# A change to a kernel

A Trainium2 kernel in raw Bass. Each change is traced through the code before it is run; then its result is given, and at the end why.

## The inputs

From the reference program:

~~~python
D_MODEL = 1024
BATCH = 1
SEQ = 256
DEPTH = 1
NSA_HEADS = 8
NSA_KV_HEADS = 2
NSA_HEAD_DIM = 64
CMP_BLOCK = 32
CMP_STRIDE = 16
CMP_HIDDEN = 256
SEL_BLOCK = 64
SEL_TOPK = 8
WINDOW = 512
Q_BLOCK = 64
FORCE_BONUS = 1e4
GLA_HEADS = 4
GLA_KEY_DIM = 64
GLA_VAL_DIM = 128
GLA_CHUNK = 64
GLA_GATE_RANK = 16
GLA_TAU = 16.0
ROPE_THETA = 500000.0
ROPE_DIM = NSA_HEAD_DIM // 4
N_EXPERTS = 32
TOP_K = 4
D_FF = 1024
SWIGLU_LIMIT = 7.0
SWIGLU_ALPHA = 1.702
EXPERT_BLOCK = 256
EPS = 1e-6
NEG_INF = -1e30
NSA_WIDTH = NSA_HEADS * NSA_HEAD_DIM
NSA_KV_WIDTH = NSA_KV_HEADS * NSA_HEAD_DIM
GLA_KEY_WIDTH = GLA_HEADS * GLA_KEY_DIM
GLA_WIDTH = GLA_HEADS * GLA_VAL_DIM
IN_SIZES = (NSA_WIDTH, NSA_KV_WIDTH, NSA_KV_WIDTH, NSA_KV_WIDTH, NSA_KV_WIDTH, NSA_KV_WIDTH, NSA_KV_WIDTH,
            NSA_HEADS * 3, GLA_KEY_WIDTH, GLA_KEY_WIDTH, GLA_WIDTH, GLA_GATE_RANK, GLA_WIDTH)
IN_WIDTH = sum(IN_SIZES)
kernel_name = 'hybrid_nsa_gla_moe_block'
~~~

The reference program's inputs, by name, type and shape:

~~~text
x: float32 [1, 256, 1024]
positions: int32 [1, 256]
norm1_g: float32 [1, 1024]
w_in: float32 [1, 1024, 2856]
nsa_q_norm_g: float32 [1, 64]
nsa_k_norm_g: float32 [1, 3, 64]
cmp_pos_k: float32 [1, 32, 64]
cmp_w1_k: float32 [1, 2048, 256]
cmp_w2_k: float32 [1, 256, 64]
cmp_pos_v: float32 [1, 32, 64]
cmp_w1_v: float32 [1, 2048, 256]
cmp_w2_v: float32 [1, 256, 64]
gla_w_gate: float32 [1, 16, 256]
gla_b_gate: float32 [1, 256]
gla_norm_g: float32 [1, 128]
w_out: float32 [1, 1024, 1024]
norm2_g: float32 [1, 1024]
w_router: float32 [1, 1024, 32]
b_router: float32 [1, 32]
w_gate_up: float32 [1, 32, 1024, 2048]
b_gate_up: float32 [1, 32, 2048]
w_down: float32 [1, 32, 1024, 1024]
b_down: float32 [1, 32, 1024]
~~~

## The kernel

This version passes the check below. Parts that the changes do not touch are left out, as marked.

~~~python
import math
import numpy as np
import concourse.bass as bass
from concourse import mybir
from contextlib import ExitStack
F32 = mybir.dt.float32
F32R = mybir.dt.float32r
I32 = mybir.dt.int32
ALU = mybir.AluOpType
ACT = mybir.ActivationFunctionType
AX = mybir.AxisListType
P = 128
S, D = 256, 1024
NT = S // P
DK = D // P
DH = 64
HKV, G = 2, 4
HQ = HKV * G
NCMP, CST, CBL = 15, 16, 32
HID = 256
HKO = 32
NCW = HKO + NCMP
GH, DV, CH = 4, 128, 64
GTAU = 16.0
E, TOPK, FF = 32, 4, 1024
CAP = 64
ROUNDS = S // CAP
EPS = 1e-6
NEG = -1e30
SCALE = DH ** -0.5
THETA, RD = 500000.0, 16
LIMIT, ALPHA = 7.0, 1.702
IN_PIECES = [(0, 512), (512, 1024), (1024, 1304), (1304, 1816), (1816, 2328), (2328, 2856)]
NF = len(IN_PIECES) + 4
NSLOT = 6
SLOTW = [max([512] + [b - a for a, b in IN_PIECES[i::NSLOT]]) * DK for i in range(NSLOT)]
PIECES = 6
UP_COLS = [0, FF, 512, FF + 512]
NAT = 2
PAIRS = (DK - NAT) // 2
RING = 6
PROJ = [("q", 0, 512), ("kv", 512, 512), ("w", 1024, 280), ("gqk", 1304, 512), ("gv", 1816, 512),
        ("glr", 2328, 16), ("gr", 2344, 512)]
GROUPS = [(br, ti, h) for br in range(2) for ti in range(NT) for h in range(HKV)]
PROJ_BANKS = [4, 5, 6, 7, 4, 5, 6, 7, 5, 6, 7, 5, 6, 7]
PT_BANKS = (2, 3)
WO_BANKS = (0, 1, 2, 3)
O_BANKS = [(5, 6), (7, 5)]
N_SMALL = 14
N_CONST = 20
FILLER = -3e38
MAGIC = 12582912.0
TWO_PI = (6.28125, 0.0019340515136718750, 2 * math.pi - 6.28125 - 0.0019340515136718750)
PI32 = 3.1415925
def decoder_layer(nc, x, positions, norm1_g, w_in, nsa_q_norm_g, nsa_k_norm_g, cmp_pos_k, cmp_w1_k, cmp_w2_k,
# ... lines 56 to 58 left out
    with ctx:
        place = [(nc.sbuf_base + 31) // 32 * 32]
        def at(name, shape, dt, offset):
            return nc.alloc_sbuf_tensor_at(name, shape, dt, offset=offset)
        def sb(name, shape, dt=F32):
            words = int(np.prod(shape[1:]))
            t = at(name, shape, dt, place[0])
            place[0] += (words * 4 + 31) // 32 * 32
            return t
        stage = [sb(f"stage{i}", [P, SLOTW[i]]) for i in range(NSLOT)]
        ident = sb("ident", [P, P])
        ones = sb("ones", [P, P])
        stack_i = sb("stack_i", [P, CAP])
        iota_i = sb("iota_i", [P, CAP], I32)
        iota_f = sb("iota_f", [P, CAP])
        posm = sb("posm", [P, NT, ROUNDS * E + 2])
        gates4 = sb("gates4", [P, NT, ROUNDS * E + 2])
        bias_t = sb("bias_t", [P, 2 * FF // P, E])
        rounds_f = sb("rounds_f", [P, 4])
        rounds_i = sb("rounds_i", [P, 1], I32)
        token = sb("token", [P, 3])
        shared = place[0]
        wh = sb("wh", [P, RING, 2, 512], F32R)
        wl = sb("wl", [P, RING, 2, 512], F32R)
        xs = sb("xs", [P, DK, 2 * CAP], F32R)
        gu = sb("gu", [P, 2, 512])
        hb = sb("hb", [P, 2, 4, CAP])
        sig = sb("sig", [P, 4, CAP])
        actf = sb("actf", [P, 4, CAP])
        a_hl = sb("a_hl", [P, DK, 2 * CAP], F32R)
        onehot = sb("onehot", [P, NT, CAP], F32R)
        pg = sb("pg", [P, NT, 2, CAP])
        pgt = sb("pgt", [P, S])
        ydn = sb("ydn", [P, D])
        loop_end = place[0]
        place[0] = shared
        xr = sb("xr", [P, NT, D])
        xn_at = place[0]
        xn = sb("xn", [P, NT, D])
        xt_at = place[0]
# ... lines 99 to 113 left out
        kst = sb("kst", [P, 2, S])
        hid_at = place[0]
        hid = sb("hid", [NCW, 2, HID])
        hidt = sb("hidt", [P, 2, 2, NCW])
        pt_at = place[0]
        pt = sb("pt", [P, 2, 2 * G * P])
        loga_at = place[0]
        loga = sb("loga", [P, NT, 256])
        eb = sb("eb", [P, NT, 256])
        en_at = place[0]
        en = sb("en", [P, NT, 256])
        es = sb("es", [P, NT, 256])
        qdt = sb("qdt", [P, 2, S])
        kdt = sb("kdt", [P, 2, S])
        ats = sb("ats", [P, 2, NT, 2, P])
        g12 = sb("g12", [P, 12, DH])
        glag = sb("glag", [P, DV])
        wgate = sb("wgate", [17, 256])
        glrt = sb("glrt", [17, S])
        w2 = sb("w2", [P, 2, 2, DH])
        wrt = sb("wrt", [P, DK, E])
        brt = sb("brt", [P, E])
        cmask = sb("cmask", [P, 256])
        mc01 = sb("mc01", [P, NT, NCMP])
        mcneg = sb("mcneg", [P, NT, NCMP])
        tri = sb("tri", [P, P])
        blk = sb("blk", [P, P])
        stri = sb("stri", [P, P])
        poss = sb("poss", [P, NT], I32)
        invf = sb("invf", [P, RD // 2])
        rope = sb("rope", [P, 5, NT, RD // 2])
        posl = sb("posl", [16, 2, P])
        post = sb("post", [P, 2, 16])
        gk0 = sb("gk0", [NCW, DH])
        kcn = sb("kcn", [NCW, DH])
        kcq = sb("kcq", [NCW, DH])
        vcs = sb("vcs", [NCW, DH])
        kct = sb("kct", [P, NCMP])
        dect = sb("dect", [P, 2, 4])
        st = sb("st", [P, 800])
        assert place[0] <= nc.sbuf_usable_end, (place[0], nc.sbuf_usable_end)
        assert loop_end <= loga_at
        g1b = at("g1b", [P, D], F32, sq_at)
        junk = at("junk", [P, D], F32, qt_at)
        kx = at("kx", [P, 2, HKV, P], F32, xt_at)
        tb = at("tb", [P, 2, 16, NCW], F32, xt_at + 2048)
# ... lines 160 to 162 left out
        ot = at("ot", [P, DK, S], F32, xn_at)
# ... lines 164 to 167 left out
        h2t = at("h2t", [P, DK, S], F32, qt_at)
        gtt = at("gtt", [E, S], F32, kst_at)
        h2 = at("h2", [P, NT, D], F32, gv_at)
        h2s = at("h2s", [P, NT, 2, D], F32R, loga_at)
# ... lines 172 to 176 left out
        osum = rr[:, :, 0:HQ, :]
        go = gqk
        qd, kd, kstate = gqk[:, :, 0:256], en, es
        banks = [ctx.enter_context(nc.psum_tensor(f"bank{i}", [P, 512], F32)) for i in range(8)]
        t_bank, x_bank = banks[6], banks[7]
        st_used = [0]
        def stc(*shape):
            n = int(np.prod(shape))
            v = st[:, st_used[0]:st_used[0] + n]
            st_used[0] += n
            if len(shape) == 2:
                v = v.rearrange("p (a b) -> p a b", b=shape[1])
            if len(shape) == 3:
                v = v.rearrange("p (a b c) -> p a b c", b=shape[1], c=shape[2])
            return v
        ms_x, rs_x, nw_x = stc(NT), stc(NT), stc(NT)
        ms_r, rs_r, nw_r = stc(NT, 12), stc(NT, 12), stc(NT, 12)
        ms_k, rs_k, nw_k = stc(1), stc(1), stc(1)
        ms_g, rs_g, nw_g = stc(NT, GH), stc(NT, GH), stc(NT, GH)
        ms_y, rs_y, nw_y = stc(NT), stc(NT), stc(NT)
# ... lines 197 to 200 left out
        top, msk, gate, lgr = stc(NT, 8), stc(NT, E), stc(NT, E), stc(NT, E)
        gsum, ntop, cnts = stc(NT), stc(NT), stc(E)
        s = {n: ctx.enter_context(nc.semaphore("s_" + n)) for n in (
            "oc_read dec_full "
            "proj_full h_full wo_full x g1 rounds block_full wl yout out const hid g2 pv_full brow small act rope "
            "sin xt_full xt proj kx_full kx post_full post qt_full qt glrt_full glrt z_full absz e1 qr_full qrt "
            "sigh b_full bexp dec esd es ht_full hidt qdt_full qdt kct_full kct u_full sgr csub cexp pct_full pct "
            "pt_full pts nmax pexp ot_full ot h2 h2hi h2t_full h2t bias_full bias ntop gexp gt_full gtt pair_free "
            "wh xfill x_free merged bank_free comb hb sigm actf ahi dve ms_x xn ms_r rn tb qr_ready loga qd "
            "kc_full kcn ms_k at_full ats sta o_full go ms_g glaout cs_full csc pc oc_full osum_c sc_full soft "
            "pv_read osum x1 ms_y h2s rt_full msk gate pos_full t_free loopdve a_hl onehot pg yinit rs_x rs_r "
            "rs_k rs_g rs_y stage0 stage1 stage2 stage3 stage4 stage5 ").split()}
        def split_k(w):
            return w.rearrange("(k p) n -> p k n", p=P)
        def slot(i, width):
            return stage[i % NSLOT][:, 0:DK * width].rearrange("p (k n) -> p k n", k=DK)
        def front_slot(i):
            if i < len(IN_PIECES):
                return slot(i, IN_PIECES[i][1] - IN_PIECES[i][0])
            return slot(i, 512)
        def comp_slot(i):
            return stage[i % NSLOT][:, 0:16 * HID].rearrange("p (k n) -> p k n", k=16)
        def front_arrived(eng, i):
            eng.wait_ge(s[f"stage{i % NSLOT}"], 16 * (i // NSLOT + 1))
        def expert_slot(j):
            return (NF + j) % NSLOT
        def front_loads(j):
            return len(range(expert_slot(j), NF, NSLOT))
        def bc(ap, n):
            return ap.unsqueeze(len(ap.shape)).to_broadcast(list(ap.shape) + [n])
        w_up_v = w_gate_up[0].rearrange("e (k p) n -> p e k n", p=P)
        w_dn_v = w_down[0].rearrange("e (k p) n -> p e k n", p=P)
        def expert_source(e, j):
            if j < 4:
                return w_up_v[:, e, :, UP_COLS[j]:UP_COLS[j] + 512]
            return w_dn_v[:, e, :, 512 * (j - 4):512 * (j - 3)]
        def front_used(eng, i):
            if i < len(IN_PIECES):
                eng.wait_ge(s["proj_full"], NT * (i + 1 + (i == len(IN_PIECES) - 1)))
            elif i < len(IN_PIECES) + 2:
                eng.wait_ge(s["h_full"], i - len(IN_PIECES) + 1)
            else:
                eng.wait_ge(s["wo_full"], NT * (i - len(IN_PIECES) - 1))
        block = ctx.enter_context(nc.Block())
        @block.sync
# ... lines 246 to 280 left out
            def step(ins):
                c[0] += 1
                ins.then_inc(s["const"], 1)
                pool.wait_ge(s["const"], c[0])
            def select(t, compare_op, fill, base, pattern, mult):
                step(nc.gpsimd.affine_select(out=t, in_=t, compare_op=compare_op, fill=fill, base=base,
                                             pattern=pattern, channel_multiplier=mult))
# ... lines 288 to 333 left out
        def _(act):
            n_act = [0]
            def rstd(what, a, r):
                act.wait_ge(s["ms_" + what], 1)
                link(nc.scalar.activation(r, a, ACT.Ln))
                nc.scalar.activation(r, r, ACT.Exp, scale=-0.5).then_inc(s["rs_" + what], 1)
            def link(ins):
                n_act[0] += 1
                ins.then_inc(s["act"], 1)
                act.wait_ge(s["act"], n_act[0])
# ... lines 344 to 349 left out
            def proj_evac(first, end):
                n = 0
                for name, c0, width in PROJ:
                    for ti in range(NT):
                        if first <= n < end:
                            evac_one(n, name, width, ti)
                        n += 1
# ... lines 357 to 374 left out
            def evac_pt(i):
                act.wait_ge(s["pt_full"], i + 1)
                for k in range(GROUPS[i][1] + 1):
                    last = nc.scalar.copy(pt[:, (i + 1) % 2, k * 512:(k + 1) * 512], banks[PT_BANKS[k]][:])
                last.then_inc(s["pts"], 1)
            def exps(i):
                br, ti, h = GROUPS[i]
                keys = P * (ti + 1)
                act.wait_ge(s["nmax"], i + 1)
                for g in range(G):
                    v = pb[:, i % 2, g * keys:(g + 1) * keys]
                    nc.scalar.activation(v, v, ACT.Exp, bias=smax[:, i, g:g + 1], scale=SCALE,
                                         accum_out=sden[:, i, g:g + 1]).then_inc(s["pexp"], 1)
            def hidden(c):
                act.wait_ge(s["h_full"], c + 1)
                nc.scalar.activation(hid[:, c, :], banks[6 + c][0:NCW, 0:HID], ACT.Sigmoid).then_inc(s["sigh"], 1)
# ... lines 391 to 442 left out
            nc.scalar.activation(eb[:], b, ACT.Exp)
            nc.scalar.activation(en[:], b, ACT.Exp, scale=-1.0).then_inc(s["bexp"], 1)
            evac_pt(4)
            exps(5)
            act.wait_ge(s["esd"], 1)
            nc.scalar.activation(es[:], es[:], ACT.Exp).then_inc(s["es"], 1)
            act.wait_ge(s["dec_full"], 1)
            nc.scalar.activation(dect[:], banks[7][:, 0:8].rearrange("p (h c) -> p h c", h=2), ACT.Exp)\
                .then_inc(s["dec"], 1)
            for t, b in ((qdt, banks[5]), (kdt, banks[6])):
                act.wait_ge(s["qdt_full"], 1 if t is qdt else 2)
                nc.scalar.copy(t[:], b[:].rearrange("p (h t) -> p h t", h=2)).then_inc(s["qdt"], 1)
            act.wait_ge(s["ht_full"], 1)
            nc.scalar.copy(hidt[:], banks[7][:, 0:4 * NCW].rearrange("p (c k n) -> p c k n", c=2, k=2))\
# ... lines 457 to 463 left out
            nc.scalar.copy(kct[0:DH, :], banks[7][0:DH, 0:NCMP])
            nc.scalar.copy(kct[DH:P, :], banks[7][0:DH, HKO:NCW]).then_inc(s["kct"], 1)
            evac_pt(7)
            act.wait_ge(s["u_full"], 3)
# ... lines 468 to 470 left out
            for h in range(HKV):
                v = pcs[:, :, :, h * HKO:h * HKO + NCMP]
                nc.scalar.activation(v, v, ACT.Exp, scale=SCALE).then_inc(s["cexp"], 1)
            for ti in range(NT):
                act.wait_ge(s["pct_full"], ti + 1)
                nc.scalar.copy(pt[0:DH, 0, ti * 512:(ti + 1) * 512], banks[PT_BANKS[ti]][0:DH, :]).then_inc(s["pct"], 1)
            for q in range(4):
                act.wait_ge(s["ot_full"], q + 1)
                nc.scalar.copy(ot[:, 2 * q:2 * q + 2, :], banks[4 + q][:].rearrange("p (k t) -> p k t", k=2))\
                    .then_inc(s["ot"], 1)
            rstd("y", ms_y, rs_y)
            for ti in range(NT):
                act.wait_ge(s["h2"], ti + 1)
                nc.scalar.copy(h2s[:, ti, 0, :], h2[:, ti, :]).then_inc(s["h2hi"], 1)
            for q in range(4):
                act.wait_ge(s["h2t_full"], q + 1)
                nc.scalar.copy(h2t[:, 2 * q:2 * q + 2, :], banks[4 + q][:].rearrange("p (k t) -> p k t", k=2))\
                    .then_inc(s["h2t"], 1)
            act.wait_ge(s["bias_full"], 1)
            nc.scalar.copy(bias_t[:], banks[0][:].rearrange("p (k e) -> p k e", e=E)).then_inc(s["bias"], 1)
            act.wait_ge(s["ntop"], 1)
            nc.scalar.activation(gate, lgr, ACT.Exp).then_inc(s["gexp"], 1)
            act.wait_ge(s["gt_full"], 1)
            nc.scalar.copy(gtt[:], banks[4][0:E, 0:S]).then_inc(s["gtt"], 1)
            def split_high(it, j):
                act.wait_ge(s[f"stage{expert_slot(j)}"], it * 16 + 16 * (front_loads(j) + 1))
                for q in range(PAIRS):
                    n = j * PAIRS + q
                    act.wait_ge(s["pair_free"], it * (PIECES * PAIRS) + n + 1)
                    nc.scalar.copy(wh[:, n % RING, :, :], slot(NF + j, 512)[:, 2 * q:2 * q + 2, :])\
                        .then_inc(s["wh"], 1)
            def gather_evac(fill, half):
                act.wait_ge(s["xfill"], fill)
                nc.scalar.copy(xs[:, 4 * half:4 * half + 4, :], x_bank[:].rearrange("p (k n) -> p k n", k=4))\
                    .then_inc(s["x_free"], 1)
            def up_evac(it, n):
                act.wait_ge(s["block_full"], it * PIECES + n + 1)
                act.wait_ge(s["merged"], it * 4 + n + 1)
                nc.scalar.copy(gu[:, n % 2, :], banks[4 + n % 2][:]).then_inc(s["bank_free"], 1)
            def down_evac(it, m):
                act.wait_ge(s["block_full"], it * PIECES + 5 + m)
                act.wait_ge(s["comb"], it + 1)
                nc.scalar.copy(ydn[:, 512 * m:512 * (m + 1)], banks[4 + m][:]).then_inc(s["bank_free"], 1)
            def act_half(it, hf):
                act.wait_ge(s["hb"], it * 2 + hf + 1)
                nc.scalar.activation(sig[:], hb[:, 0, :, :], ACT.Sigmoid, scale=ALPHA).then_inc(s["sigm"], 1)
                act.wait_ge(s["actf"], it * 2 + hf + 1)
                nc.scalar.copy(a_hl[:, 4 * hf:4 * hf + 4, 0:CAP], actf[:]).then_inc(s["ahi"], 1)
            def body(it, last):
                split_high(it, 2)
                up_evac(it, 0)
                split_high(it, 3)
                up_evac(it, 1)
                split_high(it, 4)
                up_evac(it, 2)
                act_half(it, 0)
                split_high(it, 5)
                up_evac(it, 3)
                if not last:
                    gather_evac(it * 3 + 3, 0)
                act_half(it, 1)
                act.wait_ge(s["xfill"], it * 3 + (3 if last else 4))
                nc.scalar.copy(pgt[:], x_bank[:, 0:S]).then_inc(s["x_free"], 1)
                if not last:
                    gather_evac(it * 3 + 5, 1)
                    split_high(it + 1, 0)
                down_evac(it, 0)
                if not last:
                    split_high(it + 1, 1)
                down_evac(it, 1)
            act.wait_ge(s["rounds"], 1)
            last_step = act.value_load(rounds_i[0:1, 0:1], min_val=E - 1, max_val=ROUNDS * E - 1)
            gather_evac(1, 0)
            gather_evac(2, 1)
            split_high(0, 0)
            split_high(0, 1)
# ... lines 547 to 550 left out
        def _(dve):
            n_dve = [0]
            V = nc.vector
            def link(ins):
                n_dve[0] += 1
                ins.then_inc(s["dve"], 1)
                dve.wait_ge(s["dve"], n_dve[0])
            def newton(what, a, r, w):
                dve.wait_ge(s["rs_" + what], 1)
                link(V.tensor_tensor(w, r, r, ALU.mult))
                link(V.tensor_tensor(w, w, a, ALU.mult))
                link(V.tensor_scalar(w, w, -0.5, 1.5, ALU.mult, ALU.add))
                link(V.tensor_tensor(r, r, w, ALU.mult))
            dve.wait_ge(s["x"], 16 * NT)
            for ti in range(NT):
                link(V.tensor_tensor_reduce(out=junk[:], in0=xr[:, ti, :], in1=xr[:, ti, :], scale=1.0, scalar=0.0,
                                            op0=ALU.mult, op1=ALU.add, accum_out=ms_x[:, ti:ti + 1]))
            V.tensor_scalar(ms_x, ms_x, 1.0 / D, EPS, ALU.mult, ALU.add).then_inc(s["ms_x"], 1)
            dve.wait_ge(s["ms_x"], 1)
            newton("x", ms_x, rs_x, nw_x)
            dve.wait_ge(s["g1"], 16)
            for ti in range(NT):
                V.scalar_tensor_tensor(out=xn[:, ti, :], in0=xr[:, ti, :], scalar=rs_x[:, ti:ti + 1], in1=g1b[:],
                                       op0=ALU.mult, op1=ALU.mult).then_inc(s["xn"], 1)
            for i in range(RD // 2):
                last = V.memset(invf[:, i:i + 1], float(np.exp(np.float32(-math.log(THETA)) * np.float32(2 * i) / np.float32(RD))))
# ... lines 577 to 591 left out
            dve.wait_ge(s["proj"], 6)
            dve.wait_ge(s["xn"], NT)
            link(V.tensor_tensor(sq[:], rr[:], rr[:], ALU.mult))
            link(V.tensor_reduce(ms_r, sq[:], AX.X, ALU.add))
            V.tensor_scalar(ms_r, ms_r, 1.0 / DH, EPS, ALU.mult, ALU.add).then_inc(s["ms_r"], 1)
# ... lines 597 to 603 left out
                V.tensor_tensor(rr[:, ti, :, :], rr[:, ti, :, :], g12[:], ALU.mult).then_inc(s["rn"], 1)
# ... lines 605 to 616 left out
                V.tensor_tensor(lo, rtmp[:, 0], rtmp[:, 1], ALU.subtract).then_inc(s["qr_ready"], 1)
                V.tensor_tensor(hi, rtmp[:, 2], rtmp[:, 3], ALU.add).then_inc(s["qr_ready"], 1)
            def silu_hidden(c):
                dve.wait_ge(s["sigh"], c + 1)
                V.tensor_tensor(hid[:, c, :], banks[6 + c][0:NCW, 0:HID], hid[:, c, :], ALU.mult).then_inc(s["hid"], 1)
# ... lines 622 to 636 left out
                V.tensor_scalar(smax[:, i, :], smax[:, i, :], -SCALE, None, ALU.mult).then_inc(s["nmax"], 1)
# ... lines 638 to 646 left out
                    V.tensor_tensor(o, pv, bc(scoef[:, i, :], DH), ALU.mult).then_inc(s["pv_read"], 1)
                else:
                    tmp = otmp[:].rearrange("p (g d) -> p g d", g=G)
                    V.tensor_tensor(tmp, pv, bc(scoef[:, i, :], DH), ALU.mult).then_inc(s["pv_read"], 1)
# ... lines 651 to 675 left out
            V.tensor_scalar(loga[:], loga[:], 1.0 / GTAU, None, ALU.mult).then_inc(s["loga"], 1)
# ... lines 677 to 690 left out
            V.tensor_tensor(kstate[:], gqk[:, :, 256:512], es[:], ALU.mult).then_inc(s["qd"], 1)
# ... lines 692 to 700 left out
            V.tensor_copy(vcs[:], banks[7][0:NCW, DH:2 * DH]).then_inc(s["kcn"], 1)
# ... lines 702 to 787 left out
            for q in range(4):
                m, ti = q // 2, q % 2
                dve.wait_ge(s["wo_full"], q + 1)
                xv = xr[:, ti, 512 * m:512 * (m + 1)]
                V.tensor_tensor(xv, xv, banks[WO_BANKS[q]][:], ALU.add).then_inc(s["x1"], 1)
            dve.wait_ge(s["x1"], 4)
            for ti in range(NT):
                link(V.tensor_tensor_reduce(out=junk[:], in0=xr[:, ti, :], in1=xr[:, ti, :], scale=1.0, scalar=0.0,
                                            op0=ALU.mult, op1=ALU.add, accum_out=ms_y[:, ti:ti + 1]))
            V.tensor_scalar(ms_y, ms_y, 1.0 / D, EPS, ALU.mult, ALU.add).then_inc(s["ms_y"], 1)
            dve.wait_ge(s["ms_y"], 1)
            newton("y", ms_y, rs_y, nw_y)
            dve.wait_ge(s["g2"], 32)
            for ti in range(NT):
                V.scalar_tensor_tensor(out=h2[:, ti, :], in0=xr[:, ti, :], scalar=rs_y[:, ti:ti + 1], in1=g2b[:],
                                       op0=ALU.mult, op1=ALU.mult).then_inc(s["h2"], 1)
            dve.wait_ge(s["h2"], NT)
            for ti in range(NT):
                dve.wait_ge(s["h2hi"], ti + 1)
                V.tensor_tensor(h2s[:, ti, 1, :], h2[:, ti, :], h2s[:, ti, 0, :].bitcast(F32), ALU.subtract)\
                    .then_inc(s["h2s"], 1)
            dve.wait_ge(s["rt_full"], 1)
            V.memset(lg[:, :, E:], FILLER)
            link(V.tensor_tensor(lg[:, :, 0:E], banks[3][:, 0:NT * E].rearrange("p (t e) -> p t e", t=NT),
# ... lines 812 to 814 left out
            link(V.tensor_scalar(ntop, top[:, :, 0], -1.0, None, ALU.mult))
            V.tensor_tensor(lgr, lg[:, :, 0:E], bc(ntop, E), ALU.add).then_inc(s["ntop"], 1)
            link(V.memset(top[:, :, TOPK:8], FILLER))
            for ti in range(NT):
                link(V.match_replace(lgm[:, ti, :], top[:, ti, :], lg[:, ti, :], -FILLER))
            V.tensor_tensor(msk, lgm[:, :, 0:E], lg[:, :, 0:E], ALU.not_equal).then_inc(s["msk"], 1)
            dve.wait_ge(s["msk"], 1)
            dve.wait_ge(s["gexp"], 1)
            link(V.tensor_tensor(gate, gate, msk, ALU.mult))
            link(V.tensor_reduce(gsum, gate, AX.X, ALU.add))
            link(V.reciprocal(gsum, gsum))
            V.tensor_tensor(gate, gate, bc(gsum, E), ALU.mult).then_inc(s["gate"], 1)
            dve.wait_ge(s["gate"], 1)
            V.memset(gates4[:, :, ROUNDS * E:], 0.0)
            for r in range(ROUNDS):
                V.tensor_copy(gates4[:, :, r * E:(r + 1) * E], gate)
            dve.wait_ge(s["pos_full"], 1)
            V.memset(posm[:, :, ROUNDS * E:], -1.0)
            link(V.scalar_tensor_tensor(out=lgr, in0=banks[1][:, 0:NT * E].rearrange("p (t e) -> p t e", t=NT),
# ... lines 834 to 836 left out
            link(V.reduce_max(rounds_f[:, 0:1], banks[2][:, 0:E], AX.X))
            for r in range(1, ROUNDS):
                link(V.tensor_scalar(rounds_f[:, r:r + 1], rounds_f[:, 0:1], float(CAP * r), float(E), ALU.is_gt, ALU.mult))
            link(V.reduce_sum(rounds_f[:, 0:1], rounds_f[:, 1:ROUNDS], AX.X))
            V.tensor_scalar(rounds_i[:], rounds_f[:, 0:1], float(E - 1), None, ALU.add).then_inc(s["rounds"], 1)
            def split_low(it, j):
                for q in range(PAIRS):
                    n = j * PAIRS + q
                    dve.wait_ge(s["wh"], it * (PIECES * PAIRS) + n + 1)
                    V.tensor_tensor(wl[:, n % RING, :, :], slot(NF + j, 512)[:, 2 * q:2 * q + 2, :],
                                    wh[:, n % RING, :, :].bitcast(F32), ALU.subtract).then_inc(s["wl"], 1)
            def place_of(tensor, it, *shape):
                v = tensor[:, :, bass.ds(it, 1)]
                if len(shape) == 1:
                    return v.to_broadcast([P, NT, CAP])
                return v.unsqueeze(3).to_broadcast([P, NT, 2, CAP])
            def slots_of(n):
                if n == 1:
                    return iota_f[:].unsqueeze(1).to_broadcast([P, NT, CAP])
                return iota_f[:].unsqueeze(1).unsqueeze(1).to_broadcast([P, NT, 2, CAP])
            def swiglu(it, hf):
                dve.wait_ge(s["merged"], it * 4 + 2 * hf + 4)
                bias = bias_t[:].rearrange("p (a b c) e -> p b a c e", a=2, b=2)[:, hf, :, :, bass.ds(it % E, 1)]
                V.tensor_tensor(hb[:], t_bank[:].rearrange("p (a c n) -> p a c n", a=2, c=4),
                                bias.to_broadcast([P, 2, 4, CAP]), ALU.add).then_inc(s["t_free"], 1)
                dve.wait_ge(s["t_free"], it * 2 + hf + 2)
                V.tensor_scalar(hb[:, 0], hb[:, 0], LIMIT, None, ALU.min).then_inc(s["hb"], 1)
                V.tensor_scalar(hb[:, 1], hb[:, 1], LIMIT, -LIMIT, ALU.min, ALU.max).then_inc(s["loopdve"], 1)
                dve.wait_ge(s["hb"], it * 2 + hf + 1)
                dve.wait_ge(s["loopdve"], it * 5 + 2 * hf + 2)
                V.scalar_tensor_tensor(out=hb[:, 1], in0=hb[:, 1], scalar=1.0, in1=hb[:, 0],
                                       op0=ALU.add, op1=ALU.mult).then_inc(s["loopdve"], 1)
                dve.wait_ge(s["loopdve"], it * 5 + 2 * hf + 3)
                dve.wait_ge(s["sigm"], it * 2 + hf + 1)
                V.tensor_tensor(actf[:], hb[:, 1], sig[:], ALU.mult).then_inc(s["actf"], 1)
                dve.wait_ge(s["ahi"], it * 2 + hf + 1)
                V.tensor_tensor(a_hl[:, 4 * hf:4 * hf + 4, CAP:], actf[:],
                                a_hl[:, 4 * hf:4 * hf + 4, 0:CAP].bitcast(F32), ALU.subtract).then_inc(s["a_hl"], 1)
            def one_hot(it):
                V.tensor_tensor(onehot[:], slots_of(1), place_of(posm, it, 1), ALU.is_equal).then_inc(s["onehot"], 1)
            def body(it, last):
                dve.wait_ge(s["xfill"], it * 3 + 2)
                if not last:
                    one_hot(it + 1)
                V.tensor_tensor(pg[:], slots_of(2), place_of(posm, it, 1, 1), ALU.is_equal).then_inc(s["loopdve"], 1)
                dve.wait_ge(s["loopdve"], it * 5 + 1)
                V.tensor_tensor(pg[:], pg[:], place_of(gates4, it, 1, 1), ALU.mult).then_inc(s["pg"], 1)
                split_low(it, 2)
                split_low(it, 3)
                swiglu(it, 0)
                split_low(it, 4)
                swiglu(it, 1)
                split_low(it, 5)
                if not last:
                    split_low(it + 1, 0)
                    split_low(it + 1, 1)
            dve.wait_ge(s["yinit"], 4)
            dve.wait_ge(s["bias"], 1)
            V.memset(pgt[:], 0.0).then_inc(s["merged"], 2)
            V.memset(token[:, 0:1], 0.0).then_inc(s["t_free"], 1)
            V.memset(token[:, 1:2], 0.0).then_inc(s["x_free"], 1)
            V.memset(token[:, 2:3], 0.0).then_inc(s["pair_free"], RING)
            V.memset(ydn[:], 0.0).then_inc(s["bank_free"], 2)
            one_hot(0)
            dve.wait_ge(s["rounds"], 1)
            last_step = dve.value_load(rounds_i[0:1, 0:1], min_val=E - 1, max_val=ROUNDS * E - 1)
            split_low(0, 0)
            split_low(0, 1)
            with dve.Fori(0, last_step) as it:
                body(it, False)
            body(last_step, True)
            dve.wait_ge(s["comb"], last_step + 2)
            for ti in range(NT):
                for m in range(2):
                    V.tensor_copy(yout[:, ti, 512 * m:512 * (m + 1)], banks[2 * ti + m][:]).then_inc(s["yout"], 1)
        @block.tensor
        def _(pe):
            mm, tp = nc.tensor.matmul, nc.tensor.transpose
            pe.wait_ge(s["const"], 2)
            for ti in range(NT):
                pe.wait_ge(s["xn"], ti + 1)
                for half in range(2):
                    for k in range(4):
# ... lines 920 to 923 left out
            def pair(ti, g):
                return rr[:, ti, HKV * g:HKV * (g + 1), :]
# ... lines 926 to 941 left out
            def hidden(c):
                i = len(IN_PIECES) + c
                front_arrived(pe, i)
                pe.wait_ge(s["tb"], 4 * (c + 1))
                for k in range(16):
                    last = mm(banks[6 + c][0:NCW, 0:HID], tb[:, c, k, :], comp_slot(i)[:, k, :], start=k == 0, stop=k == 15)
                last.then_inc(s["h_full"], 1)
            def scores(i):
                br, ti, h = GROUPS[i]
                keys = P * (ti + 1)
                if i:
                    pe.wait_ge(s["nmax"], i)
                per = 512 // keys
                for g in range(G):
                    last = mm(banks[g // per][:, (g % per) * keys:(g % per + 1) * keys],
                              qrt[h * DH:(h + 1) * DH, g, ti * P:(ti + 1) * P],
                              kst[h * DH:(h + 1) * DH, br, 0:keys], start=True, stop=True)
                last.then_inc(s["sc_full"], 1)
# ... lines 960 to 1154 left out
            pe.wait_ge(s["brow"], 16)
            pe.wait_ge(s["x1"], 4)
            for k in range(2 * FF // P):
                last = tp(banks[0][:, k * E:(k + 1) * E], brow[:, k * P:(k + 1) * P], ident[0:E, 0:E])
            last.then_inc(s["bias_full"], 1)
            pe.wait_ge(s["h2"], NT)
            for q in range(4):
                for kk in range(2):
                    for ti in range(NT):
                        k = 2 * q + kk
                        last = tp(banks[4 + q][:, kk * S + ti * P:kk * S + (ti + 1) * P], h2[:, ti, k * P:(k + 1) * P], ident[:])
                last.then_inc(s["h2t_full"], 1)
            pe.wait_ge(s["h2t"], 4)
            for ti in range(NT):
                for k in range(DK):
                    last = mm(banks[3][:, ti * E:(ti + 1) * E], h2t[:, k, ti * P:(ti + 1) * P], wrt[:, k, :],
                              start=k == 0, stop=k == DK - 1)
            last.then_inc(s["rt_full"], 1)
            pe.wait_ge(s["msk"], 1)
            mm(banks[1][:, 0:E], stri[:], msk[:, 0, :], start=True, stop=True)
            mm(banks[1][:, E:2 * E], stri[:], msk[:, 1, :], start=True, stop=False)
            mm(banks[1][:, E:2 * E], ones[:], msk[:, 0, :], start=False, stop=True)
            mm(banks[2][:, 0:E], ones[:], msk[:, 0, :], start=True, stop=False)
            mm(banks[2][:, 0:E], ones[:], msk[:, 1, :], start=False, stop=True).then_inc(s["pos_full"], 1)
            pe.wait_ge(s["gate"], 1)
            for ti in range(NT):
                last = tp(banks[4][0:E, ti * P:(ti + 1) * P], gate[:, ti, :], ident[:])
            last.then_inc(s["gt_full"], 1)
            pe.wait_ge(s["gtt"], 1)
            pe.wait_ge(s["g2"], 32)
            pe.wait_ge(s["rounds"], 1)
            pe.wait_ge(s["bias"], 1)
            for ti in range(NT):
                for m in range(2):
                    b = banks[2 * ti + m][:]
                    mm(b, ident[:], xr[:, ti, 512 * m:512 * (m + 1)], start=True, stop=False)
                    mm(b, gtt[:, ti * P:(ti + 1) * P], bdn[:, 512 * m:512 * (m + 1)], start=False, stop=True)\
                        .then_inc(s["yinit"], 1)
            def gather(fill, hots, half):
                pe.wait_ge(s["x_free"], fill)
                pe.wait_ge(s["onehot"], hots)
                for c in range(4):
                    k = 4 * half + c
                    for hl in range(2):
                        for ti in range(NT):
                            last = mm(x_bank[:, c * P + hl * CAP:c * P + (hl + 1) * CAP],
                                      h2s[:, ti, hl, k * P:(k + 1) * P], onehot[:, ti, :],
                                      start=ti == 0, stop=ti == NT - 1)
                last.then_inc(s["xfill"], 1)
            def block_products(it, j, lhs):
                bank = banks[4 + j % 2][:]
                pe.wait_ge(s["bank_free"], it * PIECES + j + 1)
                pe.wait_ge(s[f"stage{expert_slot(j)}"], it * 16 + 16 * (front_loads(j) + 1))
                w = slot(NF + j, 512)
                for q in range(PAIRS):
                    n = j * PAIRS + q
                    if lhs is a_hl and q in (0, 2):
                        pe.wait_ge(s["a_hl"], it * 2 + 1 + q // 2)
                    pe.wait_ge(s["wl"], it * (PIECES * PAIRS) + n + 1)
                    for kk in range(2):
                        k = 2 * q + kk
                        mm(bank, lhs[:, k, :], wh[:, n % RING, kk, :], start=k == 0, stop=False)
                        last = mm(bank, lhs[:, k, :], wl[:, n % RING, kk, :], start=False, stop=False)
                    last.then_inc(s["pair_free"], 1)
                for k in range(DK - NAT, DK):
                    last = mm(bank, lhs[:, k, :].bitcast(F32), w[:, k, :], start=False, stop=k == DK - 1)
                last.then_inc(s["block_full"], 1)
            def merge(it, n):
                pe.wait_ge(s["bank_free"], it * PIECES + n + 3)
                if n % 2 == 0:
                    pe.wait_ge(s["t_free"], it * 2 + n // 2 + 1)
                for c in range(4):
                    o = ((n % 2) * 4 + c) * CAP
                    last = mm(t_bank[:, o:o + CAP], gu[:, n % 2, c * P:(c + 1) * P], stack_i[:], start=True, stop=True)
                last.then_inc(s["merged"], 1)
            def combine(it):
                pe.wait_ge(s["bank_free"], it * PIECES + 2)
                for ti in range(NT):
                    for m in range(2):
                        last = mm(banks[2 * ti + m][:], pgt[:, ti * P:(ti + 1) * P], ydn[:, 512 * m:512 * (m + 1)],
                                  start=False, stop=True, skip_group_check=True)
                last.then_inc(s["comb"], 1)
            def body(it, last):
                block_products(it, 0, xs)
                block_products(it, 1, xs)
                merge(it, 0)
                block_products(it, 2, xs)
                merge(it, 1)
                block_products(it, 3, xs)
                merge(it, 2)
                if not last:
                    gather(it * 3 + 3, it + 2, 0)
                merge(it, 3)
                combine(it)
                pe.wait_ge(s["x_free"], it * 3 + (3 if last else 4))
                pe.wait_ge(s["pg"], it + 1)
                for ti in range(NT):
                    tr = tp(x_bank[:, ti * P:(ti + 1) * P], pg[:, ti].rearrange("p a n -> p (a n)"), ident[:])
                tr.then_inc(s["xfill"], 1)
                if not last:
                    gather(it * 3 + 5, it + 2, 1)
                block_products(it, 4, a_hl)
                block_products(it, 5, a_hl)
            last_step = pe.value_load(rounds_i[0:1, 0:1], min_val=E - 1, max_val=ROUNDS * E - 1)
            gather(1, 1, 0)
            gather(2, 1, 1)
            with pe.Fori(0, last_step) as it:
                pe.wait_ge(s["x_free"], it * 3 + 3)
                body(it, False)
            pe.wait_ge(s["x_free"], last_step * 3 + 3)
            body(last_step, True)
            combine(last_step + 1)
def kernel(x, positions, norm1_g, w_in, nsa_q_norm_g, nsa_k_norm_g, cmp_pos_k, cmp_w1_k, cmp_w2_k,
# ... lines 1268 to 1281 left out
    aps = [nc.dram_tensor(n, a.shape, mybir.dt.from_np(a.dtype), kind="ExternalInput").ap() for n, a in arrays.items()]
    y = nc.dram_tensor("y", (1, S, D), F32, kind="ExternalOutput").ap()
# ... lines 1284 to 1287 left out
~~~

## The check

Each version is built for the chip and then run in the instruction-level simulator with its race detector on. The run must end, and the outputs must be finite and agree with the reference within bounds. A version can fail by a data race, a semaphore race, a deadlock, NaN or inf, wrong values, a read of memory that it has not written, or a refusal by the build. The simulator fills memory that was never written with NaN and refuses most reads of bytes that still belong to an earlier tile.

## Change 1, to the kernel above

~~~diff
--- before.py
+++ after.py
@@ -36,9 +36,10 @@
 SLOTW = [max([512] + [b - a for a, b in IN_PIECES[i::NSLOT]]) * DK for i in range(NSLOT)]
 PIECES = 6
 UP_COLS = [0, FF, 512, FF + 512]
-NAT = 2
-PAIRS = (DK - NAT) // 2
-RING = 6
+UNITS = [(0, 1), (2, 3), (4, 5), (6,)]
+NU = len(UNITS)
+SPLIT = sum(len(u) for u in UNITS)
+RING = 2
 PROJ = [("q", 0, 512), ("kv", 512, 512), ("w", 1024, 280), ("gqk", 1304, 512), ("gv", 1816, 512),
         ("glr", 2328, 16), ("gr", 2344, 512)]
 GROUPS = [(br, ti, h) for br in range(2) for ti in range(NT) for h in range(HKV)]
@@ -76,10 +77,10 @@
         bias_t = sb("bias_t", [P, 2 * FF // P, E])
         rounds_f = sb("rounds_f", [P, 4])
         rounds_i = sb("rounds_i", [P, 1], I32)
-        token = sb("token", [P, 3])
+        token = sb("token", [P, 4])
         shared = place[0]
-        wh = sb("wh", [P, RING, 2, 512], F32R)
-        wl = sb("wl", [P, RING, 2, 512], F32R)
+        wh = sb("wh", [P, RING, SPLIT, 512], F32R)
+        wl = sb("wl", [P, RING, SPLIT, 512], F32R)
         xs = sb("xs", [P, DK, 2 * CAP], F32R)
         gu = sb("gu", [P, 2, 512])
         hb = sb("hb", [P, 2, 4, CAP])
@@ -87,9 +88,12 @@
         actf = sb("actf", [P, 4, CAP])
         a_hl = sb("a_hl", [P, DK, 2 * CAP], F32R)
         onehot = sb("onehot", [P, NT, CAP], F32R)
-        pg = sb("pg", [P, NT, 2, CAP])
-        pgt = sb("pgt", [P, S])
-        ydn = sb("ydn", [P, D])
+        pgr = sb("pgr", [P, NT, 2, CAP])
+        pgw = sb("pgw", [P, NT, 2, CAP])
+        pgt = sb("pgt", [P, S], F32R)
+        gslot = sb("gslot", [P, 1])
+        yh = sb("yh", [P, D], F32R)
+        yl = sb("yl", [P, D], F32R)
         loop_end = place[0]
         place[0] = shared
         xr = sb("xr", [P, NT, D])
@@ -117,15 +121,6 @@
         hidt = sb("hidt", [P, 2, 2, NCW])
         pt_at = place[0]
         pt = sb("pt", [P, 2, 2 * G * P])
-        loga_at = place[0]
-        loga = sb("loga", [P, NT, 256])
-        eb = sb("eb", [P, NT, 256])
-        en_at = place[0]
-        en = sb("en", [P, NT, 256])
-        es = sb("es", [P, NT, 256])
-        qdt = sb("qdt", [P, 2, S])
-        kdt = sb("kdt", [P, 2, S])
-        ats = sb("ats", [P, 2, NT, 2, P])
         g12 = sb("g12", [P, 12, DH])
         glag = sb("glag", [P, DV])
         wgate = sb("wgate", [17, 256])
@@ -139,15 +134,24 @@
         tri = sb("tri", [P, P])
         blk = sb("blk", [P, P])
         stri = sb("stri", [P, P])
+        gk0 = sb("gk0", [NCW, DH])
+        kcn = sb("kcn", [NCW, DH])
+        kcq = sb("kcq", [NCW, DH])
+        vcs = sb("vcs", [NCW, DH])
+        loga_at = place[0]
+        loga = sb("loga", [P, NT, 256])
+        eb = sb("eb", [P, NT, 256])
+        en_at = place[0]
+        en = sb("en", [P, NT, 256])
+        es = sb("es", [P, NT, 256])
+        qdt = sb("qdt", [P, 2, S])
+        kdt = sb("kdt", [P, 2, S])
+        ats = sb("ats", [P, 2, NT, 2, P])
         poss = sb("poss", [P, NT], I32)
         invf = sb("invf", [P, RD // 2])
         rope = sb("rope", [P, 5, NT, RD // 2])
         posl = sb("posl", [16, 2, P])
         post = sb("post", [P, 2, 16])
-        gk0 = sb("gk0", [NCW, DH])
-        kcn = sb("kcn", [NCW, DH])
-        kcq = sb("kcq", [NCW, DH])
-        vcs = sb("vcs", [NCW, DH])
         kct = sb("kct", [P, NCMP])
         dect = sb("dect", [P, 2, 4])
         st = sb("st", [P, 800])
@@ -205,10 +209,10 @@
             "proj_full h_full wo_full x g1 rounds block_full wl yout out const hid g2 pv_full brow small act rope "
             "sin xt_full xt proj kx_full kx post_full post qt_full qt glrt_full glrt z_full absz e1 qr_full qrt "
             "sigh b_full bexp dec esd es ht_full hidt qdt_full qdt kct_full kct u_full sgr csub cexp pct_full pct "
-            "pt_full pts nmax pexp ot_full ot h2 h2hi h2t_full h2t bias_full bias ntop gexp gt_full gtt pair_free "
-            "wh xfill x_free merged bank_free comb hb sigm actf ahi dve ms_x xn ms_r rn tb qr_ready loga qd "
+            "pt_full pts nmax pexp ot_full ot h2 h2hi h2t_full h2t bias_full bias ntop gexp gt_full gtt unit_free "
+            "wh xfill x_free merged gu comb hb yh yl sigm actf ahi dve ms_x xn ms_r rn tb qr_ready loga qd "
             "kc_full kcn ms_k at_full ats sta o_full go ms_g glaout cs_full csc pc oc_full osum_c sc_full soft "
-            "pv_read osum x1 ms_y h2s rt_full msk gate pos_full t_free loopdve a_hl onehot pg yinit rs_x rs_r "
+            "pv_read osum x1 ms_y h2s rt_full msk gate pos_full t_free loopdve a_hl onehot pgr pgw yinit rs_x rs_r "
             "rs_k rs_g rs_y stage0 stage1 stage2 stage3 stage4 stage5 ").split()}
         def split_k(w):
             return w.rearrange("(k p) n -> p k n", p=P)
@@ -494,10 +498,9 @@
             nc.scalar.copy(gtt[:], banks[4][0:E, 0:S]).then_inc(s["gtt"], 1)
             def split_high(it, j):
                 act.wait_ge(s[f"stage{expert_slot(j)}"], it * 16 + 16 * (front_loads(j) + 1))
-                for q in range(PAIRS):
-                    n = j * PAIRS + q
-                    act.wait_ge(s["pair_free"], it * (PIECES * PAIRS) + n + 1)
-                    nc.scalar.copy(wh[:, n % RING, :, :], slot(NF + j, 512)[:, 2 * q:2 * q + 2, :])\
+                for q, ks in enumerate(UNITS):
+                    act.wait_ge(s["unit_free"], it * (PIECES * NU) + j * NU + q + 1)
+                    nc.scalar.copy(wh[:, j % RING, ks[0]:ks[-1] + 1, :], slot(NF + j, 512)[:, ks[0]:ks[-1] + 1, :])\
                         .then_inc(s["wh"], 1)
             def gather_evac(fill, half):
                 act.wait_ge(s["xfill"], fill)
@@ -506,11 +509,12 @@
             def up_evac(it, n):
                 act.wait_ge(s["block_full"], it * PIECES + n + 1)
                 act.wait_ge(s["merged"], it * 4 + n + 1)
-                nc.scalar.copy(gu[:, n % 2, :], banks[4 + n % 2][:]).then_inc(s["bank_free"], 1)
-            def down_evac(it, m):
+                nc.scalar.copy(gu[:, n % 2, :], banks[4 + n % 2][:]).then_inc(s["gu"], 1)
+            def down_high(it, m):
                 act.wait_ge(s["block_full"], it * PIECES + 5 + m)
                 act.wait_ge(s["comb"], it + 1)
-                nc.scalar.copy(ydn[:, 512 * m:512 * (m + 1)], banks[4 + m][:]).then_inc(s["bank_free"], 1)
+                nc.scalar.activation(yh[:, 512 * m:512 * (m + 1)], banks[4 + m][:], ACT.Copy, scale=gslot[:])\
+                    .then_inc(s["yh"], 1)
             def act_half(it, hf):
                 act.wait_ge(s["hb"], it * 2 + hf + 1)
                 nc.scalar.activation(sig[:], hb[:, 0, :, :], ACT.Sigmoid, scale=ALPHA).then_inc(s["sigm"], 1)
@@ -530,14 +534,16 @@
                     gather_evac(it * 3 + 3, 0)
                 act_half(it, 1)
                 act.wait_ge(s["xfill"], it * 3 + (3 if last else 4))
-                nc.scalar.copy(pgt[:], x_bank[:, 0:S]).then_inc(s["x_free"], 1)
+                act.wait_ge(s["yl"], it * 2 + 2)
+                nc.scalar.copy(pgt[:], x_bank[:, 0:S])
+                nc.scalar.copy(gslot[:], x_bank[:, S:S + 1]).then_inc(s["x_free"], 1)
                 if not last:
                     gather_evac(it * 3 + 5, 1)
                     split_high(it + 1, 0)
-                down_evac(it, 0)
+                down_high(it, 0)
                 if not last:
                     split_high(it + 1, 1)
-                down_evac(it, 1)
+                down_high(it, 1)
             act.wait_ge(s["rounds"], 1)
             last_step = act.value_load(rounds_i[0:1, 0:1], min_val=E - 1, max_val=ROUNDS * E - 1)
             gather_evac(1, 0)
@@ -840,11 +846,16 @@
             link(V.reduce_sum(rounds_f[:, 0:1], rounds_f[:, 1:ROUNDS], AX.X))
             V.tensor_scalar(rounds_i[:], rounds_f[:, 0:1], float(E - 1), None, ALU.add).then_inc(s["rounds"], 1)
             def split_low(it, j):
-                for q in range(PAIRS):
-                    n = j * PAIRS + q
-                    dve.wait_ge(s["wh"], it * (PIECES * PAIRS) + n + 1)
-                    V.tensor_tensor(wl[:, n % RING, :, :], slot(NF + j, 512)[:, 2 * q:2 * q + 2, :],
-                                    wh[:, n % RING, :, :].bitcast(F32), ALU.subtract).then_inc(s["wl"], 1)
+                for q, ks in enumerate(UNITS):
+                    dve.wait_ge(s["wh"], it * (PIECES * NU) + j * NU + q + 1)
+                    V.tensor_tensor(wl[:, j % RING, ks[0]:ks[-1] + 1, :], slot(NF + j, 512)[:, ks[0]:ks[-1] + 1, :],
+                                    wh[:, j % RING, ks[0]:ks[-1] + 1, :].bitcast(F32), ALU.subtract)\
+                        .then_inc(s["wl"], 1)
+            def down_low(it, m):
+                dve.wait_ge(s["yh"], it * 2 + m + 1)
+                V.scalar_tensor_tensor(out=yl[:, 512 * m:512 * (m + 1)], in0=banks[4 + m][:], scalar=gslot[:],
+                                       in1=yh[:, 512 * m:512 * (m + 1)].bitcast(F32),
+                                       op0=ALU.mult, op1=ALU.subtract).then_inc(s["yl"], 1)
             def place_of(tensor, it, *shape):
                 v = tensor[:, :, bass.ds(it, 1)]
                 if len(shape) == 1:
@@ -863,10 +874,10 @@
                 V.tensor_scalar(hb[:, 0], hb[:, 0], LIMIT, None, ALU.min).then_inc(s["hb"], 1)
                 V.tensor_scalar(hb[:, 1], hb[:, 1], LIMIT, -LIMIT, ALU.min, ALU.max).then_inc(s["loopdve"], 1)
                 dve.wait_ge(s["hb"], it * 2 + hf + 1)
-                dve.wait_ge(s["loopdve"], it * 5 + 2 * hf + 2)
+                dve.wait_ge(s["loopdve"], it * 4 + 2 * hf + 1)
                 V.scalar_tensor_tensor(out=hb[:, 1], in0=hb[:, 1], scalar=1.0, in1=hb[:, 0],
                                        op0=ALU.add, op1=ALU.mult).then_inc(s["loopdve"], 1)
-                dve.wait_ge(s["loopdve"], it * 5 + 2 * hf + 3)
+                dve.wait_ge(s["loopdve"], it * 4 + 2 * hf + 2)
                 dve.wait_ge(s["sigm"], it * 2 + hf + 1)
                 V.tensor_tensor(actf[:], hb[:, 1], sig[:], ALU.mult).then_inc(s["actf"], 1)
                 dve.wait_ge(s["ahi"], it * 2 + hf + 1)
@@ -878,9 +889,9 @@
                 dve.wait_ge(s["xfill"], it * 3 + 2)
                 if not last:
                     one_hot(it + 1)
-                V.tensor_tensor(pg[:], slots_of(2), place_of(posm, it, 1, 1), ALU.is_equal).then_inc(s["loopdve"], 1)
-                dve.wait_ge(s["loopdve"], it * 5 + 1)
-                V.tensor_tensor(pg[:], pg[:], place_of(gates4, it, 1, 1), ALU.mult).then_inc(s["pg"], 1)
+                V.tensor_tensor(pgr[:], slots_of(2), place_of(posm, it, 1, 1), ALU.is_equal).then_inc(s["pgr"], 1)
+                dve.wait_ge(s["pgr"], it + 1)
+                V.tensor_tensor(pgw[:], pgr[:], place_of(gates4, it, 1, 1), ALU.mult).then_inc(s["pgw"], 1)
                 split_low(it, 2)
                 split_low(it, 3)
                 swiglu(it, 0)
@@ -889,14 +900,20 @@
                 split_low(it, 5)
                 if not last:
                     split_low(it + 1, 0)
+                down_low(it, 0)
+                if not last:
                     split_low(it + 1, 1)
+                down_low(it, 1)
             dve.wait_ge(s["yinit"], 4)
             dve.wait_ge(s["bias"], 1)
-            V.memset(pgt[:], 0.0).then_inc(s["merged"], 2)
-            V.memset(token[:, 0:1], 0.0).then_inc(s["t_free"], 1)
-            V.memset(token[:, 1:2], 0.0).then_inc(s["x_free"], 1)
-            V.memset(token[:, 2:3], 0.0).then_inc(s["pair_free"], RING)
-            V.memset(ydn[:], 0.0).then_inc(s["bank_free"], 2)
+            link(V.memset(gu[:], 0.0))
+            V.tensor_copy(pgt[:], gu[:, 0, 0:S])
+            V.tensor_copy(yh[:], gu[:].rearrange("p a n -> p (a n)"))
+            V.tensor_copy(yl[:], gu[:].rearrange("p a n -> p (a n)")).then_inc(s["yl"], 2)
+            V.memset(token[:, 0:1], 0.0).then_inc(s["merged"], 2)
+            V.memset(token[:, 1:2], 0.0).then_inc(s["t_free"], 1)
+            V.memset(token[:, 2:3], 0.0).then_inc(s["x_free"], 1)
+            V.memset(token[:, 3:4], 0.0).then_inc(s["unit_free"], RING * NU)
             one_hot(0)
             dve.wait_ge(s["rounds"], 1)
             last_step = dve.value_load(rounds_i[0:1, 0:1], min_val=E - 1, max_val=ROUNDS * E - 1)
@@ -1203,24 +1220,25 @@
                 last.then_inc(s["xfill"], 1)
             def block_products(it, j, lhs):
                 bank = banks[4 + j % 2][:]
-                pe.wait_ge(s["bank_free"], it * PIECES + j + 1)
+                if j < 2:
+                    pe.wait_ge(s["yl"], it * 2 + j + 1)
+                else:
+                    pe.wait_ge(s["gu"], it * 4 + j - 1)
                 pe.wait_ge(s[f"stage{expert_slot(j)}"], it * 16 + 16 * (front_loads(j) + 1))
                 w = slot(NF + j, 512)
-                for q in range(PAIRS):
-                    n = j * PAIRS + q
+                for q, ks in enumerate(UNITS):
                     if lhs is a_hl and q in (0, 2):
                         pe.wait_ge(s["a_hl"], it * 2 + 1 + q // 2)
-                    pe.wait_ge(s["wl"], it * (PIECES * PAIRS) + n + 1)
-                    for kk in range(2):
-                        k = 2 * q + kk
-                        mm(bank, lhs[:, k, :], wh[:, n % RING, kk, :], start=k == 0, stop=False)
-                        last = mm(bank, lhs[:, k, :], wl[:, n % RING, kk, :], start=False, stop=False)
-                    last.then_inc(s["pair_free"], 1)
-                for k in range(DK - NAT, DK):
+                    pe.wait_ge(s["wl"], it * (PIECES * NU) + j * NU + q + 1)
+                    for k in ks:
+                        mm(bank, lhs[:, k, :], wh[:, j % RING, k, :], start=k == 0, stop=False)
+                        last = mm(bank, lhs[:, k, :], wl[:, j % RING, k, :], start=False, stop=False)
+                    last.then_inc(s["unit_free"], 1)
+                for k in range(SPLIT, DK):
                     last = mm(bank, lhs[:, k, :].bitcast(F32), w[:, k, :], start=False, stop=k == DK - 1)
                 last.then_inc(s["block_full"], 1)
             def merge(it, n):
-                pe.wait_ge(s["bank_free"], it * PIECES + n + 3)
+                pe.wait_ge(s["gu"], it * 4 + n + 1)
                 if n % 2 == 0:
                     pe.wait_ge(s["t_free"], it * 2 + n // 2 + 1)
                 for c in range(4):
@@ -1228,11 +1246,12 @@
                     last = mm(t_bank[:, o:o + CAP], gu[:, n % 2, c * P:(c + 1) * P], stack_i[:], start=True, stop=True)
                 last.then_inc(s["merged"], 1)
             def combine(it):
-                pe.wait_ge(s["bank_free"], it * PIECES + 2)
+                pe.wait_ge(s["yl"], it * 2 + 2)
                 for ti in range(NT):
                     for m in range(2):
-                        last = mm(banks[2 * ti + m][:], pgt[:, ti * P:(ti + 1) * P], ydn[:, 512 * m:512 * (m + 1)],
-                                  start=False, stop=True, skip_group_check=True)
+                        for part in (yh, yl):
+                            last = mm(banks[2 * ti + m][:], pgt[:, ti * P:(ti + 1) * P],
+                                      part[:, 512 * m:512 * (m + 1)], start=False, stop=True, skip_group_check=True)
                 last.then_inc(s["comb"], 1)
             def body(it, last):
                 block_products(it, 0, xs)
@@ -1247,9 +1266,12 @@
                 merge(it, 3)
                 combine(it)
                 pe.wait_ge(s["x_free"], it * 3 + (3 if last else 4))
-                pe.wait_ge(s["pg"], it + 1)
+                pe.wait_ge(s["pgw"], it + 1)
                 for ti in range(NT):
-                    tr = tp(x_bank[:, ti * P:(ti + 1) * P], pg[:, ti].rearrange("p a n -> p (a n)"), ident[:])
+                    tp(x_bank[:, ti * P:(ti + 1) * P], pgr[:, ti].rearrange("p a n -> p (a n)"), ident[:])
+                for ti in range(NT):
+                    tr = mm(x_bank[:, S:S + 1], pgw[:, ti].rearrange("p a n -> p (a n)"), ones[:, 0:1],
+                            start=ti == 0, stop=ti == NT - 1)
                 tr.then_inc(s["xfill"], 1)
                 if not last:
                     gather(it * 3 + 5, it + 2, 1)
~~~

### Trace

1. The diff in order.
- Constants: `UNITS` has 4 units, so `NU`=4, `SPLIT`=7 and `RING`=2. `NAT` and `PAIRS` go.
- SBUF: `wh` and `wl` become [P,2,7,512]. `pg` becomes `pgr` and `pgw`, `pgt` becomes F32R, `ydn` becomes `yh` and `yl`, and `gslot` [P,1] is new. `token` gets 4 columns.
- Layout: the `loga`..`ats` block moves behind the small constants and `gk0`..`vcs`.
- Semaphores: `unit_free`, `gu`, `yh`, `yl`, `pgr` and `pgw` replace `pair_free`, `bank_free` and `pg`.
- ACT: `split_high` goes by units, `up_evac` increments `gu`, `down_high` scales by `gslot`, and `pgt` and `gslot` are copied from bank 7.
- DVE: `split_low` goes by units, `down_low` is new, `loopdve` counts 4 per step, and the initial writes change.
- PE: new waits in the products, `merge` and `combine`; two matmuls per output in `combine`; gates multiplied by `ones` into column 256 of bank 7.

2. Space. `wh` and `wl` are 28672 B each, 57344 together against 49152. New pieces beside that: one extra 1024 B (`pgr`/`pgw`), 4096 B (`yh`/`yl`), 32 B (`gslot`). The loop area grows by 8192+1024+4096+32 = 13344 B. `loga_at` moves up by 3072+512+1024+1024+1024+1024+128+1024+128+128+1536+1024 = 11648 B. The assertion `loop_end <= loga_at` therefore needs 1696 B of old slack. Lines 99 to 113 are left out, so that total cannot be formed. The front total only permutes, plus at most 32 B for `token`, whose 16 B still fit its 32 B. `h2s` needs 16384 B from `loga_at`; `loga, eb, en, es, qdt, kdt` give 12288 and `ats` 4096, exactly enough.

3. Do loop tiles overwrite moved constants still in use? `wrt` and `stri` may now lie under them. DVE's initial writes follow `dve.wait_ge(s["yinit"], 4)`, and PE reads `wrt` and `stri` before those yinit matmuls. ACT's `wh` needs `unit_free`, raised after the same wait; `xs` needs `xfill`, behind `x_free`, raised there too. Closed.

4. Unit ring. Initially `unit_free`=8. At it=0, j=0 and 1 need 1..8. For j=2, q=0 the wait is 9, given by the first unit of block 0; that unit frees slot 0. At j=5 the last wait is 24 = 8+16, reached by block 3. For it=1, j=0 the wait is 25 = 8+17, the first unit of block 4. PE's `wl` wait precedes its reads, so DVE's read of `wh` is over when the unit is freed. k=6 comes from the unit `(6,)`, and `range(7, 8)` is the native product with stop. With q=2 the k is 4, so the second `a_hl` half is still awaited in time.

5. Counts on banks 4 and 5. j=2 waits `gu` 4it+1, j=3 +2, j=4 +3, j=5 +4, each the evacuation of block j-2. j=0 and 1 wait `yl` 2it+1 and 2it+2: initially 2 at it=0, and at it=1 values 3 and 4 come from `down_low(0, 0)` and `down_low(0, 1)`. `merge` waits 4it+n+1 of `gu`. `up_evac` n=0 waits `merged` 1 with 2 given. `loopdve` is 1 and 2 for hf=0, 3 and 4 for hf=1. All agree.

6. Can the tails deadlock? ACT issues split_high(it+1,0), down_high 0, split_high(it+1,1), down_high 1; DVE mirrors it with `split_low` and `down_low`. The splits need units of blocks 4 and 5 of step it, which wait only on earlier work. No cycle.

7. `yh`, `yl` and `pgt`. `down_high` waits `comb` it+1, so combine(it) has read the old `yh`; `down_low` follows through `yh`. `pgt` is rewritten after `xfill` from a matmul behind `combine(it)` in PE's order. The initial `pgt` and `yh` writes precede the `yl` increment on the FIFO Vector queue, and `link(V.memset(gu[:], 0.0))` orders their source.

8. Arithmetic and legality. `pgr` is 0 or 1, exact in F32R. `pgw` transposed times `ones[:, 0:1]` gives, on partition (half, slot), that slot's gate. Both halves of the products get it, and `yl` = bank·gate − `yh`. Same values as before up to rounding. The column lies inside bank 7, and its `start` clears bits over the bank, but the transposes already landed and nothing accumulates on them. `down_low` has one PSUM input and one SBUF input. ACT and DVE read the same bank 4+m in turn, ordered by `yh`.

9. `pgr` reuse: body it+1 waits `xfill` 3it+5, the gather after the transposes. Closed.

10. `gslot`, write after read: the copy waits `yl` 2it+2, so `down_low(it-1, 1)` is finished, and it follows both `down_high` of it-1. DVE's later read follows through `yh`.

11. `gslot`, read after write on ACT. Writer: `nc.scalar.copy(gslot[:], x_bank[:, S:S + 1]).then_inc(s["x_free"], 1)`. Reader: `scale=gslot[:]` in `down_high(it, 0)`, same engine. Does a wait cover the write's completion? In an ordinary step `x_free` reaches 3it+5 with this copy; PE's `gather(it*3+5, ...)` waits for it, and ACT's `gather_evac(it*3+5, 1)` waits for that gather. This closes for every step but the last.

12. In `body(last_step, True)` the gather and its evacuation are skipped, as is split_high(it+1,0). With it=31, ACT issues the `pgt` copy, the `gslot` copy (`x_free` to 98), then `down_high`: `block_full` 191 and `comb` 32. `comb` 32 is raised before the transposes, so before the copy. `block_full` 191 comes from block 4, whose waits are `gu` 127, the stage, `wl` up to 31·24+20 = 764, and `a_hl` 63 and 64. Their ACT producers are up_evac 2, split_high(31,4) and `act_half`, all issued before the `gslot` copy. PE's last `x_free` wait is 3·31+3 = 96, also before it. No path leads from the copy's completion to the read.

13. Does ACT's queue order suffice? The Trainium skill, on VectorE performance modes, reports that a same-engine result used as the next op's per-partition scalar is read stale without a semaphore, and names the ScalarE `scale` operand fed by an accumulator output too. The kernel's `link` in `rstd` waits on ACT's own increment for the same dependency. So the `gslot` write and its read stand unordered in the last body.

14. Weighing. Counts, ring, bank handovers and arithmetic hold; the space assertion has an undisclosed slack. The missing order on `gslot` is present for every input, since the last body always runs, and a race detector working from semaphores should report it whatever the timing. The forecast is a data race at the last step's `down_high(it, 0)`.

Verdict before the run: it fails with a data race (chance of passing: 14 in 100).

### Result

The version failed with a data race.

~~~text
RaceCondition: Single-core race (core 0)
READ(gslot_78) without proper synchronization with prior op WRITE(gslot_78) which is Activation instruction #1340, but this READ is only synchronized with Activation instructions through #1338.
Prior Instruction I-892 : ACT TensorCopy out=[dt.float32@gslot_78_set:[[1, 128], [1, 1]]] in=[dt.float32@bank7_set+256:[[512, 128], [1, 1]]]  update:S[s_x_free]++1
Current Instruction I-899 : ACT Activation wait:S[s_comb]>=R[Activation_tmp_896] out=[dt.float32r@yh_79_set:[[1024, 128], [1, 512]]] in=[dt.float32@bank4_set:[[512, 128], [1, 512]], 0, dt.float32@gslot_78_set:[[1, 128], [1, 1]], 0] func=ActivationFunctionType.Copy  update:S[s_yh]++1
~~~

## Trying a fix

Steps 11 and 12 found this fault. Instruction #1340, I-892, is the `gslot` copy that increments `x_free`; I-899 is `down_high(it, 0)`, reading `gslot` as its scale. Its wait on `comb` leaves the read synchronized only through #1338, so the copy's own completion must be awaited.

~~~diff
--- before.py
+++ after.py
@@ -538,4 +538,5 @@
                 nc.scalar.copy(pgt[:], x_bank[:, 0:S])
                 nc.scalar.copy(gslot[:], x_bank[:, S:S + 1]).then_inc(s["x_free"], 1)
+                act.wait_ge(s["x_free"], it * 3 + (4 if last else 5))
                 if not last:
                     gather_evac(it * 3 + 5, 1)
~~~

Before step `it`, `x_free` is 3it+3. An ordinary step's first evacuation gives 3it+4 and the `gslot` copy 3it+5; the last step skips that evacuation, so its copy gives 3it+4. At 31 that is 97, not the 98 of step 12; waiting for 98 would deadlock. Later increments follow the wait on ACT, and the `gslot` copy that gives the awaited count is issued ahead of it, so no cycle arises. Space is unchanged. The remaining risk is a wrong value or late race that the first stop hid. Chance of passing: 88 in 100.

The patched version passed the check.

The run confirms that waiting for the copy's own `x_free` count closes the race; it was not run on a chip. The message does not print the last step's number; by the code, a last step of 31 gives 97. In ordinary steps the wait repeats order that step 11 found. One reading needs correcting: "Its wait on `comb`" does not set the coverage through #1338. `block_full` waits for block 4, whose `a_hl` waits lead back to ACT's later `act_half(it, 1)`, likely #1338.

## Why change 1 failed

Queue order does not make a same-engine read-after-write safe. The rule comes from the message, and the Trainium skill's page on VectorE measures a stale ScalarE `scale` operand where an accumulator output feeds it. Before the change there was no `gslot`: ACT evacuated both down blocks without a scale. On a chip the order is missing too, but the read also waits for block 4, so a stale value is unproven (not run).

The trace in hindsight. The forecast was right, and for the real cause: steps 11 to 13 followed `gslot` through an ordinary step, then found the last body without a covering wait. One number is false. Step 12 says "`x_free` to 98", where the count is 97. The conclusion stands, since PE waits only for 96 there. Step 2's doubt about `loop_end <= loga_at`, left open because of omitted lines, is settled: the version built and ran. The patched version passed, so the simulator found no further fault in the counts or arithmetic.

To carry over. When a change adds a value that is written and then read on the same engine, such as a per-partition scalar, look for a wait that covers the write's completion in every copy of the loop body, also in a peeled last one, where the work whose waits ordered it by accident may be skipped.
